# A change to a kernel

A Trainium2 kernel in Tile. Each change is traced through the code before it is run; then its result is given, and at the end why.

## The inputs

From the reference program:

~~~python
D_MODEL = 1024
BATCH = 1
SEQ = 2048
DEPTH = 1
DEC_BATCH = 8
DEC_SEQ = 16
PAST_LEN = 128
CHUNK = 64
GDN_HEADS = 4
GDN_HEAD_DIM = 128
GDN_WIDTH = GDN_HEADS * GDN_HEAD_DIM
SC_WIDTH = D_MODEL - GDN_WIDTH
GDN_CONV = 4
SC_CONV = 3
D_FF = -(-8 * D_MODEL // (3 * 256)) * 256
EPS = 1e-6
OFF_QKV = 3 * GDN_WIDTH
OFF_Z = OFF_QKV + GDN_WIDTH
OFF_B = OFF_Z + GDN_HEADS
OFF_A = OFF_B + GDN_HEADS
OFF_SB = OFF_A + SC_WIDTH
OFF_SC = OFF_SB + SC_WIDTH
IN_DIM = OFF_SC + SC_WIDTH
kernel_name = 'hybrid_gdn_shortconv_stream_step'
_drawn_inputs = setup_inputs
def setup_inputs(seed: int = 0) -> dict:
    key = jax.random.key(seed)
    ks = jax.random.split(key, 24)
    f32 = jnp.float32
    def nrm(k, shape, scale):
        return jax.random.normal(k, shape, f32) * scale
    def gain(k, shape):
        return 1.0 + 0.02 * jax.random.normal(k, shape, f32)
    dt = jnp.exp(jax.random.uniform(ks[9], (DEPTH, GDN_HEADS), f32, np.log(1e-3), np.log(1e-1)))
    return {
        'x_prompt': nrm(ks[0], (BATCH, SEQ, D_MODEL), 1.0),
        'x_sample': nrm(ks[1], (DEC_BATCH, DEC_SEQ, D_MODEL), 1.0),
        'cache_gdn_conv': nrm(ks[2], (DEPTH, DEC_BATCH, GDN_CONV - 1, 3 * GDN_WIDTH), 1.0),
        'state_gdn': nrm(ks[3], (DEPTH, DEC_BATCH, GDN_HEADS, GDN_HEAD_DIM, GDN_HEAD_DIM), 0.05),
        'cache_sc_conv': nrm(ks[4], (DEPTH, DEC_BATCH, SC_CONV - 1, SC_WIDTH), 1.0),
        'norm_mix_pre': gain(ks[5], (DEPTH, D_MODEL)),
        'w_in': nrm(ks[6], (DEPTH, D_MODEL, IN_DIM), D_MODEL ** -0.5),
        'conv_qkv_w': nrm(ks[7], (DEPTH, GDN_CONV, 3 * GDN_WIDTH), GDN_CONV ** -0.5),
        'a_log': jnp.log(jax.random.uniform(ks[8], (DEPTH, GDN_HEADS), f32, 1.0, 16.0)),
        'dt_bias': dt + jnp.log(-jnp.expm1(-dt)),
        'gdn_norm_w': gain(ks[10], (DEPTH, GDN_HEAD_DIM)),
        'conv_sc_w': nrm(ks[11], (DEPTH, SC_CONV, SC_WIDTH), SC_CONV ** -0.5),
        'w_o': nrm(ks[12], (DEPTH, D_MODEL, D_MODEL), D_MODEL ** -0.5),
        'norm_mix_post': gain(ks[13], (DEPTH, D_MODEL)),
        'norm_ffn_pre': gain(ks[14], (DEPTH, D_MODEL)),
        'w_gate': nrm(ks[15], (DEPTH, D_MODEL, D_FF), D_MODEL ** -0.5),
        'w_up': nrm(ks[16], (DEPTH, D_MODEL, D_FF), D_MODEL ** -0.5),
        'w_down': nrm(ks[17], (DEPTH, D_FF, D_MODEL), D_FF ** -0.5),
        'norm_ffn_post': gain(ks[18], (DEPTH, D_MODEL)),
    }
def setup_inputs(seed=0):
    import zlib
    import numpy as np
    out = dict(_drawn_inputs(seed))
    spreads = {}
    factors = {'gdn_norm_w': 5.744, 'norm_mix_post': 3.327, 'norm_ffn_pre': 3.429, 'norm_ffn_post': 5.037}
    for name, (base, spread) in spreads.items():
        noise = np.random.default_rng([zlib.crc32(name.encode()), seed]).standard_normal(out[name].shape)
        drawn = base * np.exp(spread * noise) if base else spread * noise
        out[name] = __import__('jax').numpy.asarray(drawn.astype(out[name].dtype))
    for name, factor in factors.items():
        out[name] = (out[name] * factor).astype(out[name].dtype)
    return out
~~~

## The kernel

This version passes the check below. Parts that the changes do not touch are left out, as marked.

~~~python
from contextlib import ExitStack
import numpy as np
import concourse.bass as bass
import concourse.tile as tile
from concourse import mybir
from concourse._compat import with_exitstack
F32 = mybir.dt.float32
F32R = mybir.dt.float32r
BF16 = mybir.dt.bfloat16
AF = mybir.ActivationFunctionType
ALU = mybir.AluOpType
PSUM = bass.MemoryType.PSUM
DRAM = bass.MemoryType.DRAM
P = 128
D = 1024
KD = D // P
# ... lines 17 to 23 left out
EPS = 1e-6
NEG = -1.0e30
GROUPS = [[0, 1, 2, 3], [4, 5, 6, 7], [8, 9, 10], [11, 12, 16], [13, 14, 15]]
PLACE = {t: (gi, i) for gi, g in enumerate(GROUPS) for i, t in enumerate(g)}
MAXT = max(len(g) for g in GROUPS)
# ... lines 29 to 49 left out
NDR = 4
# ... lines 51 to 67 left out
    same = (i[:, None] // LS) == (i[None, :] // LS)
# ... lines 69 to 100 left out
):
    nc = tc.nc
    V, A, G, T = nc.vector, nc.scalar, nc.gpsimd, nc.tensor
# ... lines 104 to 113 left out
    x2d = [dram.tile([P, D], F32, name=f"x2d{t}") for t in range(NT)]
# ... lines 115 to 125 left out
    def rstd(small, ss, n, scale, eps, tag):
        m = small.tile([P, n], F32, tag=tag[0] + "m", name=tag + "m")
        V.tensor_scalar(out=m, in0=ss, scalar1=scale, scalar2=eps, op0=ALU.mult, op1=ALU.add)
        r = small.tile([P, n], F32, tag=tag + "r", name=tag + "r")
        G.tensor_tensor(out=r, in0=m, in1=neghalf[:, :n], op=ALU.pow)
        return r
# ... lines 132 to 137 left out
    with ExitStack() as ph:
# ... lines 139 to 142 left out
        small = ph.enter_context(tc.tile_pool(name="small", bufs=2))
# ... lines 144 to 174 left out
        G.memset(ones_r.bitcast(F32), 1.0)
# ... lines 176 to 203 left out
        def x_rows_load(tiles, i, nx):
            if not i:
                nx["ss"] = small.tile([P, 2 * MAXT], F32, tag="xss", name="xss")
# ... lines 207 to 213 left out
        def x_rows(i, nx):
            for q, xt in enumerate(nx["xt"]):
                acc = nx["ss"][:, q * MAXT + i:q * MAXT + i + 1]
                with tc.issue_after(mark["A"].ins):
                    A.activation(xt, xt, AF.Square, accum_out=acc)
        def x_factors(tiles, nx):
            n = len(tiles)
            ss = nx["ss"]
            V.tensor_add(ss[:, :n], ss[:, :n], ss[:, MAXT:MAXT + n])
            nx["rg"] = diagonal(rstd(small, ss[:, :n], n, 1.0 / D, EPS, "x"), n)
# ... lines 224 to 240 left out
        def weights(j, gi):
# ... lines 242 to 244 left out
            if not (gi <= late or (gi == RAWG and j % 2)):
                wloads.append(nc.sync.dma_start(out=w2.bitcast(F32), in_=wsplit[j]))
                while stores:
                    stores.pop()()
# ... lines 249 to 251 left out
            for q in range(parts):
# ... lines 253 to 255 left out
                mark["rest"] = V.tensor_tensor(out=wl[:, c], in0=wr[:, c], in1=wh[:, c].bitcast(F32), op=ALU.subtract)
            wloads.append(wload)
            while stores and len(wloads) > 3:
                stores.pop(0)()
# ... lines 260 to 264 left out
        def fetch():
            if order:
                j, gi = order.pop(0)
# ... lines 268 to 283 left out
        def flush(ins=None):
            with tc.issue_after(ins.ins) if ins and held_silu else ExitStack():
                while held_silu:
                    held_silu.pop(0)()
        def segments(flat, pc, o, n):
            return flat[:, pc + o:pc + o + NS * n].rearrange("p (s x) -> p s x", s=NS)
        def conv_qkv(tiles, ci, ps, dst, rb):
# ... lines 291 to 297 left out
            G.tensor_copy(R[:, 0:3], hist[:, ci, :])
            evacuate(R[:, 3:3 + pc], ps[:, :pc], rb, 0, pc)
            G.tensor_copy(hist[:, ci, :], R[:, pc:pc + 3])
# ... lines 301 to 311 left out
            mark["V"] = taps(acc[:, :f], lambda d: R[:, d:d + f], w, 4)
# ... lines 313 to 324 left out
        def sumsq(ps, n, ss, h):
            sq = cp.tile([P, W1], F32, tag="cs", name="sq")
            A.activation(sq[:, :n * P], ps[:, :n * P], AF.Square)
            V.tensor_reduce(out=ss[:, :4 * n].rearrange("p (t h) -> p h t", h=H)[:, h], in_=sq[:, :n * P].rearrange("p (t d) -> p t d", d=P),
# ... lines 329 to 331 left out
        def finish_block(j, ps, g):
            tiles, n, rb = g["tiles"], g["n"], g["rb"]
# ... lines 334 to 376 left out
            if kind == "H":
# ... lines 378 to 381 left out
                G.tensor_copy(u[:, 0:2], shist[:, h, :])
                V.tensor_mul(u[:, 2:2 + pc], cs[:, :pc], ps[:, :pc])
                G.tensor_copy(shist[:, h, :], u[:, pc:pc + 2])
# ... lines 385 to 391 left out
                mark["V"] = taps(acc[:, :f], lambda d: u[:, d:d + f], w, 3)
            if kind == "B":
                acc = g["acc"]
                last = h == 3 and g["gi"] + 1 == len(GROUPS)
                yo = wk.tile([P, W1], F32, tag="ye", name="yo") if last else cp.tile([P, W1], F32, tag="cs", name="yo")
# ... lines 397 to 401 left out
                if last:
# ... lines 403 to 499 left out
        def key_norms(g):
            m = 4 * g["n"]
            ssk, c2, rt = g["ssk"], sm("c2"), sm("rt")
            V.tensor_scalar_add(ssk[:, :m], ssk[:, :m], EPS)
            G.tensor_tensor(out=rt[:, :m], in0=ssk[:, :m], in1=half[:, :m], op=ALU.pow)
# ... lines 505 to 520 left out
        def solve_load(g):
# ... lines 522 to 527 left out
            if n < MAXT:
                G.memset(pk, 0.0)
            if g["npr"] < n:
                G.memset(U[:, g["npr"]], 0.0)
# ... lines 532 to 552 left out
        def level_a(g):
            n, npr, ud, td = g["n"], g["npr"], g["ud"], g["td"]
            ps = bank()
            for i in range(npr):
                for h in range(H):
                    q = (4 * i + h) * 32
                    for b in (0, 64):
                        r1, r2 = slice(b, b + 32), slice(b + 32, b + 64)
                        T.matmul(ps[r2, q:q + 32], AU[r1, i, h, r2], td[r1, i, h, :], start=True, stop=True)
# ... lines 562 to 572 left out
        def level_b(g):
            npr, ud, xs = g["npr"], g["ud"], g["xs"]
            ps = bank()
            for i in range(npr):
                for h in range(H):
                    q = (4 * i + h) * 32
                    for b in (0, 64):
                        r1, r2 = slice(b, b + 32), slice(b + 32, b + 64)
                        T.matmul(ps[r2, q:q + 32], ud[r2, i, h, :], xs[r2, i, h, 0:32], start=True, stop=True)
                        T.matmul(ps[r1, q:q + 32], xs[r2, i, h, 0:32], ud[r2, i, h, :], start=True, stop=True)
            p4 = lambda r: ps[r, 0:128 * npr].rearrange("p (t h c) -> p t h c", t=npr, h=H)
            for b in (0, 64):
                r1, r2 = slice(b, b + 32), slice(b + 32, b + 64)
                V.tensor_scalar_mul(U[r1, :npr, :, r2], p4(r1), -1.0)
                if b == 0:
                    V.tensor_scalar_mul(AU[r2, :npr, :, r1], p4(r2), -1.0)
            G.memset(AU[0:32, :npr, :, 32:64], 0.0)
# ... lines 590 to 616 left out
        def out_norm(g, i, o):
# ... lines 618 to 621 left out
            V.tensor_scalar(out=e, in0=g["ssq"][:, 4 * i:4 * i + 4], scalar1=EPS, scalar2=P * P * EPS, op0=ALU.add, op1=ALU.mult)
            V.tensor_add(e, e, sso)
            f = rstd(small, e, H, 1.0 / P, 0.0, "of")
# ... lines 625 to 633 left out
                nc.scalar.dma_start(out=mixo[g["tiles"][i]], in_=ot)
            else:
                last_stores.append((mixo[g["tiles"][i]], ot))
# ... lines 637 to 683 left out
        def sample_start(g, i):
# ... lines 685 to 687 left out
            G.memset(kz, 0.0)
            G.memset(qz, 0.0)
            kl = AU[:, MAXT - 1]
            G.tensor_tensor(out=kl, in0=g["kt"][:, :, i, :], in1=bc(g["tl"][:, 4 * i:4 * i + 4]), op=ALU.mult)
            smp.update(kz=kz, qz=qz, kl=kl, neG=g["neG"][:, 4 * i:4 * i + 4], r=g["vt"][:, :, MAXT - 1], yt=[q[:, W1 - P:] for q in g["qT"]],
                       o=g["sz"][:, :, W1 - P:], ye=g["dt"][:, MAXT - 1, 0:2], pair=pair)
        def sample_head(g, i, h):
# ... lines 695 to 699 left out
            for z, src in ((kz, g["kT"][h]), (qz, g["qT"][h])):
                z2, s2 = (a.rearrange("p (j x) -> p j x", j=NS // 2) for a in (z, src[:, c]))
                for e in range(2):
                    G.tensor_copy(z2[:, :, 48 * e:48 * e + LS], s2[:, :, LS * e:LS * e + LS])
# ... lines 704 to 815 left out
        tiles = GROUPS[0]
# ... lines 817 to 821 left out
        G.memset(idle.bitcast(F32), 0.0)
# ... lines 823 to 833 left out
        for k, raw in enumerate(raws):
# ... lines 835 to 839 left out
            with tc.issue_after(mark["cast"].ins), tc.issue_after(mark["rest"].ins):
# ... lines 841 to 846 left out
                if k in (3, 7):
                    sq = sqs.pop()
                    squared = V.tensor_add(sqs[-1][:, :c], sqs[-1][:, :c], sq[:, :c])
                if k == 7:
                    sq = sqs.pop()
# ... lines 852 to 861 left out
        rx = rstd(small, psn[:, :2 * n].rearrange("p (t c) -> p t c", c=2)[:, :, 0], n, 1.0 / D, EPS, "x")
# ... lines 863 to 874 left out
        G.memset(hist, 0.0)
        G.memset(shist, 0.0)
# ... lines 877 to 886 left out
        G.memset(U, 0.0)
# ... lines 888 to 895 left out
        for gi, tiles in enumerate(GROUPS):
# ... lines 897 to 904 left out
            for slot, j in enumerate(SEQS[min(gi, 2)]):
                jj, *w = pending.pop(0)
# ... lines 907 to 909 left out
                for s, ks in enumerate((range(0, 3), range(3, 6), range(6, 8))):
# ... lines 911 to 922 left out
                    for f in events.pop(3 * slot + s, ()):
# ... lines 924 to 942 left out
        gpost = op.tile([P, D], F32, name="gpost")
        ojunk = op.tile([P, 512], BF16, name="ojunk")
        spare = [op.tile([P, D], F32, tag="hx", name="hx"), op.tile([P, KD, P], F32, tag="ht", name="ht"),
                 oa.tile([P, KD, P], F32, tag="mr", name="mr")]
        wo = {k: [oa.tile([P, D], F32R, name=f"{nm}{k}") for nm in ("woh", "wol")] for k in reversed(range(KD))}
# ... lines 948 to 955 left out
        for k in range(KD):
# ... lines 957 to 962 left out
            else:
                wr = op.tile([P, D], F32, tag="xo", name="wor", bufs=2)
# ... lines 965 to 972 left out
        def o_load(t):
# ... lines 974 to 980 left out
            xt = op.tile([P, D], F32, tag="xo", name="xo", bufs=2)
# ... lines 982 to 984 left out
        def o_tile(t):
            mr, xt = rows_in.pop(t)
            halves_m = [mix_split(mr[kh]) if t else ready_m[kh] for kh in range(2)]
            if t + 1 < NT:
                rows_in[t + 1] = o_load(t + 1)
            pss = [psd.tile([P, 512], F32, tag="d", name="dbank"), tbank()]
            for kh in range(2):
                mh, ml = halves_m[kh]
                for j in range(4):
                    k = 4 * kh + j
                    for ci, (m_, w_) in enumerate(((mh, woh), (mh, wol), (ml, woh))):
                        for n in range(2):
                            T.matmul(pss[n], m_[:, j, :], w_[k][:, n * 512:(n + 1) * 512],
                                     start=(k == 0 and ci == 0), stop=(k == KD - 1 and ci == 2))
            ss = op.tile([P, 4], F32, tag="oss", name="oss", bufs=2)
            for n in range(2):
                A.activation(ojunk, pss[n], AF.Square, accum_out=ss[:, n:n + 1])
            V.tensor_add(ss[:, 0:1], ss[:, 0:1], ss[:, 1:2])
            r = rstd(op, ss[:, 0:1], 1, 1.0 / D, EPS, "ox")
            for n in range(2):
                c = slice(n * 512, (n + 1) * 512)
                V.scalar_tensor_tensor(pss[n], pss[n], r, gpost[:, c], op0=ALU.mult, op1=ALU.mult)
                omark["V"] = V.tensor_add(xt[:, c], xt[:, c], pss[n])
            nc.scalar.dma_start(out=x2d[t], in_=xt)
            if t + 1 < NT:
                o_rows(t, xt, ss)
            else:
                omark["last"] = lambda: o_rows(t, xt, ss)
        def o_rows(t, xt, ss):
            for n in range(2):
                omark["A"] = A.activation(ojunk, xt[:, n * 512:(n + 1) * 512], AF.Square, accum_out=ss[:, 2 + n:3 + n])
            V.tensor_add(ss[:, 2:3], ss[:, 2:3], ss[:, 3:4])
            r = rstd(op, ss[:, 2:3], 1, 1.0 / D, EPS, "oy")
            hx = op.tile([P, D], F32, tag="hx", name="hx") if t else spare[0]
            V.tensor_scalar_mul(hx, xt, r)
            ht = op.tile([P, KD, P], F32, tag="ht", name="ht") if t else spare[1]
            for n in range(2):
                ps = pft.tile([P, 512], F32, tag="t", name="ftbank")
                for q in range(4):
                    k = 4 * n + q
                    T.transpose(ps[:, q * P:(q + 1) * P], hx[:, k * P:(k + 1) * P], ident)
                V.tensor_mul(ht[:, 4 * n:4 * n + 4, :], ps.rearrange("p (k c) -> p k c", k=4),
                             g_ffn[:, 4 * n:4 * n + 4].unsqueeze(2).broadcast_to([P, 4, P]))
            gi, i = FPLACE[t]
            nc.scalar.dma_start(out=hTd[gi][:, :, i * P:(i + 1) * P], in_=ht)
        for t in range(O_SPLIT):
            o_tile(t)
    nbank = [0]
    def fbank():
        i = nbank[0] % 8
        nbank[0] += 1
        pool, tag = (pft, "t") if i < 8 - NPD - NPT else (pst, "t") if i < 8 - NPD else (psd, "d")
        return pool.tile([P, 512], F32, tag=tag, name="fbank")
    dring, dprep, cast, wl = {}, [], [], []
    SUMS = ("sA", "sB", "sC", "sD")
    SUMF = range(12, 20, 2)
    def down_chunk(ch):
        c = len(FCHUNKS[ch]) // 2
        def load(q):
            r = []
            for f in (FCHUNKS[ch][2 * q], FCHUNKS[ch][2 * q + 1]):
                t = dr.tile([P, D], F32, tag="dr", name="dr", bufs=4)
                with tc.issue_after(wl[0].ins) if not dring else ExitStack():
                    nc.sync.dma_start(out=t, in_=w_dn[f])
                r += [t[:, :512], t[:, 512:]]
            return r
        def part(i, q):
            b11, b12, b21, b22 = raw[q]
            if i == 1:
                V.tensor_sub(b11, b12, b11)
            elif i == 2:
                V.tensor_sub(b12, b22, b12)
            elif i == 3:
                V.tensor_sub(b11, b22, b11)
            elif i == 5:
                V.tensor_sub(b11, b11, b21)
            v = (b11, b11, b12, b11, b21, b11, b22)[i]
            n = len(dring)
            m = n % NDW
            if NDR <= m < NDR + 2:
                w = [ks.tile([P, 512], F32R, tag=nm, name=nm) for nm in SUMS[2 * (m - NDR):2 * (m - NDR) + 2]]
            else:
                pool, b = (dr, NDR) if m < NDR else (da, NDQ) if m < NDR + 2 + NDQ else (dn, NDW - NDR - 2 - NDQ)
                w = pool.tile([P, 2, 512], F32R, tag="dw", name="dw", bufs=b)
# ... lines 1069 to 1075 stand in the diff
        for lo in range(0, c, 2):
            qs = range(lo, min(lo + 2, c))
            for q in qs:
                raw[q] = load(q)
                yield
            for i in range(7):
                for q in qs:
                    part(i, q)
                    yield
    def prep_step(n):
        for _ in range(n):
            if dprep:
                try:
                    next(dprep[0])
                except StopIteration:
                    dprep.pop(0)
    dorder = range(len(FCHUNKS))
    late = ctx.enter_context(ExitStack())
    KH = KD // 2
    PARTS = ("B11", "T3", "T1", "T2", "B21", "T4", "B22")
    HW = max(len(g) for g in FGROUPS) * P // 2
    with ExitStack() as ph:
        ks = ctx.enter_context(tc.tile_pool(name="ks", bufs=1, reuse_waits="tile"))
        fp = ph.enter_context(tc.tile_pool(name="fp", bufs=1, reuse_waits="tile"))
        def ffn_load(gi, fs):
            hw = len(FGROUPS[gi]) * P // 2
            for k in range(KD):
                h = fs.tile([P, 2 * HW], F32, tag="h", name="fh", bufs=KD)
                nc.sync.dma_start(out=h[:, :2 * hw], in_=hTd[gi][:, k, :])
                yield h
        def blocks(gi, hs, k):
            hw = len(FGROUPS[gi]) * P // 2
            return hs[k][:, :hw], hs[k][:, hw:2 * hw], hs[KH + k][:, :hw], hs[KH + k][:, hw:2 * hw]
        def ffn_sums(gi, hs, fs, sums=None, ks=range(KH)):
            hw = len(FGROUPS[gi]) * P // 2
            t3, t2 = sums or ([], [])
            for k in ks:
                b11, b12, b21, b22 = blocks(gi, hs, k)
                t3.append(fs.tile([P, HW], F32, tag="t3", name="ft3", bufs=KH)[:, :hw])
                V.tensor_sub(t3[k], b22, b12)
                V.tensor_sub(b12, b12, b11)
                t2.append(fs.tile([P, HW], F32, tag="t2", name="ft2", bufs=KH)[:, :hw])
                V.tensor_sub(t2[k], b22, b12)
            return t3, t2
        def ffn_prep(gi, hs, sums=None, fs=None):
            hw = len(FGROUPS[gi]) * P // 2
            t3, t2 = sums or ([], [blocks(gi, hs, k)[1] for k in range(KH)])
            X = {nm: ([], []) for nm in PARTS}
            for nm in PARTS:
                for k in range(KH):
                    b11, b12, b21, b22 = blocks(gi, hs, k)
                    if nm == "T3" and not sums:
                        t3.append(ks.tile([P, 512], F32R, tag=SUMS[k], name="ft3").bitcast(F32)[:, :hw])
                        V.tensor_sub(t3[k], b22, b12)
                    elif nm == "T1" and not sums:
                        V.tensor_sub(b12, b12, b11)
                    elif nm == "T2" and not sums:
                        V.tensor_sub(b12, b22, b12)
                    elif nm == "T4":
                        V.tensor_sub(t2[k], b21, t2[k])
                    v = t3[k] if nm == "T3" else {"B11": b11, "B21": b21, "B22": b22, "T1": b12}.get(nm, t2[k])
                    h = fp.tile([P, HW], F32R, tag=f"xh{nm}{k}", name="xh")
                    l = fp.tile([P, HW], F32R, tag=f"xl{nm}{k}", name="xl")
                    A.copy(h[:, :hw], v)
                    V.tensor_sub(l[:, :hw], v, h[:, :hw].bitcast(F32))
                    X[nm][0].append(h)
                    X[nm][1].append(l)
                yield X
        with tc.tile_pool(name="fs", bufs=1, reuse_waits="tile") as fs:
            hload = ffn_load(0, fs)
            hs = [next(hload) for _ in range(KH)]
            o_tile(O_SPLIT)
            hs += hload
            prep = ffn_prep(0, hs, fs=fs)
            for i in range(len(PARTS)):
                with tc.issue_after(omark["A"].ins), tc.issue_after(omark["V"].ins):
                    hid = next(prep)
                if i + 1 < len(PARTS):
                    o_tile(O_SPLIT + 1 + i)
        fe = ph.enter_context(tc.tile_pool(name="fe", bufs=1, reuse_waits="tile"))
# ... lines 1156 to 1160 left out
        def gu_weights(gi, f):
            pool = fb if (gi * NF + f) % 2 else fe
            rg = pool.tile([P, D], F32, tag="rg", name="rg")
            ru = pool.tile([P, D], F32, tag="ru", name="ru")
            a11, a12, a21, a22 = rg[:, :512], rg[:, 512:], ru[:, :512], ru[:, 512:]
            e0 = V if gi else G
# ... lines 1167 to 1181 left out
            for i, (v, e) in enumerate(((a11, e0), (s[2], V), (s[0], G), (s[1], V), (a12, e0), (a22, e0), (s[3], V))):
# ... lines 1183 to 1193 left out
        def ffetch(n=7):
            if n == 7 and not forder:
                return
            if not fpend or len(fpend[-1][2]) == 7:
                gi, f = forder.pop(0)
# ... lines 1199 to 1201 left out
        def product(ps, w, b, first):
            wh, wl = w
            bh, bl = b
            hw = ps.shape[-1]
            for k in range(KH):
                c = slice(k * P, (k + 1) * P)
                for ci, (w_, b_) in enumerate(((wh, bh), (wh, bl), (wl, bh))):
                    T.matmul(ps, w_[:, c], b_[k][:, :hw], start=(first and k == 0 and ci == 0),
                             stop=(k == KH - 1 and ci == 2), skip_group_check=not first)
        def gu_start(gi, f, X):
            hw = len(FGROUPS[gi]) * P // 2
            g_, f_, W, _ = fpend[0]
            assert (g_, f_) == (gi, f)
            banks = [fbank()[:, :hw] for _ in range(4)]
            for b, w, nm in zip(banks, W, ("B11", "T3", "T1", "T2")):
                product(b, w, X[nm], True)
            return banks
        for t in range(O_SPLIT + len(PARTS), NT):
            if t == NT - 1:
                ffetch(NWE)
            o_tile(t)
        ps_a.close()
        fb = ph.enter_context(tc.tile_pool(name="fb", bufs=1, reuse_waits="tile"))
        side = ExitStack()
        ffetch(7 - NWE)
        def gate_up(gi, f, X, banks):
            n = len(FGROUPS[gi])
            hw = n * P // 2
            g_, f_, W, _ = fpend.pop(0)
            def ct(nm):
                return fb.tile([P, HW], F32, tag=nm, name=nm)[:, :hw]
            w = dict(zip(("A12", "A22", "S4"), W[4:]))
            b1, b3, b4, b2 = banks
            s1, s7, s5 = ct("m1"), ct("m7"), ct("m5")
            A.copy(s1, b1)
            A.copy(s7, b3)
            ins = A.copy(s5, b4)
            with tc.issue_after(ins.ins):
                while fstores:
                    nc.scalar.dma_start(**fstores.pop(0))
            product(b1, w["A12"], X["B21"], False)
            product(b3, w["A22"], X["T4"], False)
            product(b4, w["S4"], X["B22"], False)
            ffetch()
            u2 = ct("u2")
            V.tensor_add(u2, s1, b2)
            (V if gi else G).tensor_tensor(out=s7, in0=s7, in1=s5, op=ALU.add)
            sg0 = ct("m5")
            A.activation(sg0, b1, AF.Silu)
            c21, c12 = ct("c21"), ct("c12")
            V.tensor_add(c21, u2, b3)
            (V if gi else G).tensor_tensor(out=s7, in0=s7, in1=u2, op=ALU.add)
            V.tensor_add(c12, u2, b4)
            gmark["A"] = A.activation(c12, c12, AF.Silu)
            ch, kk = FCH[f]
            q, c = kk // 2, len(FCHUNKS[ch]) // 2
            if kk % 2 == 0:
                a11 = fb.tile([P, HW], F32, tag="a11", name="a11", bufs=2)
                a21 = fb.tile([P, HW], F32, tag="a21", name="a21", bufs=2)
                held[gi] = a11, a21
                v1, v2 = a11[:, :hw], a21[:, :hw]
            else:
                a11, a21 = held[gi]
                pt = fb.tile([P, 6, HW], F32, tag="pt", name="pt")
                v1, v2 = pt[:, 3, :hw], pt[:, 4, :hw]
            V.tensor_mul(v1, c21, sg0)
            gmark["V"] = V.tensor_mul(v2, s7, c12)
            if n % 2:
                for vi, v in enumerate((v1, v2)):
                    fstores.append(dict(out=lastd[ch][:, kk % 2, q, vi * 64:vi * 64 + 64], in_=v[:, hw - 64:hw]))
            if kk % 2:
                a11, a21, a12, a22 = a11[:, :hw], a21[:, :hw], v1, v2
                V.tensor_add(pt[:, 0, :hw], a21, a22)
                V.tensor_sub(pt[:, 1, :hw], a11, a21)
                V.tensor_sub(pt[:, 2, :hw], pt[:, 0, :hw], a11)
                V.tensor_sub(pt[:, 5, :hw], pt[:, 2, :hw], a12)
                for j in range(n // 2):
                    fstores.append(dict(out=partd[gi][ch][j, :, 1:7, q, :], in_=pt[:, :, j * P:(j + 1) * P]))
            else:
                fstores.append(dict(out=partd[gi][ch][:, :, 0, q, :].rearrange("j p c -> p j c"),
# ... lines 1282 to 1288 stand in the diff
                *_, hid = ffn_prep(gi, hs, t3)
            for f in range(NF):
                gate_up(gi, f, hid, gu_start(gi, f, hid))
                if (gi, f) == (0, 0):
                    omark["last"]()
                    ps_o.close()
                    fd = side.enter_context(tc.tile_pool(name="fd", bufs=1, reuse_waits="tile", side="right"))
                if f == 3 and gi + 1 < len(FGROUPS):
                    hload, hs = ffn_load(gi + 1, fd), []
                if gi + 1 < len(FGROUPS):
                    if 4 <= f < 4 + KD:
                        with tc.issue_after(wl[0].ins):
                            hs.append(next(hload))
                    if f in SUMF:
                        with tc.issue_after(gmark["V"].ins):
                            t3 = ffn_sums(gi + 1, hs, fd, t3 if f > SUMF[0] else None, [SUMF.index(f)])
                elif f == 2:
                    side.close()
                    dr = late.enter_context(tc.tile_pool(name="dr", bufs=1, reuse_waits="tile", side="right"))
                    c = len(FCHUNKS[0]) // 2
                    a = dr.tile([P, 2, c * P], F32, tag="ar0", name="ar0")
                    with tc.issue_after(wl[0].ins):
                        nc.sync.dma_start(out=a, in_=partd[0][0][0, :, 0:2].rearrange("p i q c -> p i (q c)"))
                    first_parts = [dr.tile([P, 2, c * P], F32R, name=f"as0{i}") for i in range(3)]
                elif f == 4:
                    with tc.issue_after(gmark["A"].ins), tc.issue_after(gmark["V"].ins):
                        for i, b in enumerate(first_parts[:2]):
                            A.copy(b[:, 0], a[:, i])
                            V.tensor_sub(b[:, 1], a[:, i], b[:, 0].bitcast(F32))
                    a = dr.tile([P, 2, c * P], F32, tag="ar0", name="ar0")
                    with tc.issue_after(wl[0].ins):
                        nc.sync.dma_start(out=a[:, 0], in_=partd[0][0][1, :, 0].rearrange("p q c -> p (q c)"))
                    dprep += [down_chunk(ch) for ch in dorder]
                    prep_step(1)
                elif f == 7:
                    with tc.issue_after(gmark["A"].ins), tc.issue_after(gmark["V"].ins):
                        b = first_parts[2]
                        A.copy(b[:, 0], a[:, 0])
                        V.tensor_sub(b[:, 1], a[:, 0], b[:, 0].bitcast(F32))
                    prep_step(1)
                elif 10 <= f < 12 + NDR:
                    with tc.issue_after(gmark["A"].ins), tc.issue_after(gmark["V"].ins):
                        prep_step(1)
    with ExitStack() as ph:
        da = ph.enter_context(tc.tile_pool(name="da", bufs=1, reuse_waits="tile"))
        dn = ph.enter_context(tc.tile_pool(name="dn", bufs=1, reuse_waits="tile"))
        MC = max(len(c) for c in FCHUNKS)
        def acc_add(dst, ps, eng=V):
            if eng is V:
                V.tensor_add(dst, dst, ps)
            else:
                G.tensor_tensor(out=dst, in0=dst, in1=ps, op=ALU.add)
        def rows(u):
            gi, j = u
            g, hw = FGROUPS[gi][0] * P, len(FGROUPS[gi]) * P // 2
            n = P if j < len(FGROUPS[gi]) // 2 else 64
            return [(g + j * P, n), (g + hw + j * P, n)]
        yr = y.rearrange("t p d -> (t p) d")
        def load_x2(xt, p0, r0, n):
            while n:
                t, o = divmod(r0, P)
                m = min(n, P - o)
                nc.sync.dma_start(out=xt[p0:p0 + m], in_=x2d[t][o:o + m])
                p0, r0, n = p0 + m, r0 + m, n - m
        def split(v, e, first=False):
            n = v.shape[-1]
            a = da.tile([P, 2, MC * P // 2], F32R, tag="as", name="as", bufs=NDA)
            ins = A.copy(a[:, 0, :n], v)
            if first:
                cast[:] = [ins]
            e.tensor_tensor(out=a[:, 1, :n], in0=v, in1=a[:, 0, :n].bitcast(F32), op=ALU.subtract)
            return a
        def load_parts(src, lo, hi):
            n = src.shape[-2] * P
            a = da.tile([P, 4 * MC * P // 2], F32, tag="ar", name="ar", bufs=3)
            a = a[:, :(hi - lo) * n].rearrange("p (i c) -> p i c", c=n)
            nc.sync.dma_start(out=a, in_=src[:, lo:hi].rearrange("p i q c -> p i (q c)"))
            return [a[:, i] for i in range(hi - lo)]
        def product(ps, ch, a, i, start):
            c = len(FCHUNKS[ch]) // 2
            while (ch, i, c - 1) not in dring:
                prep_step(1)
            for q in range(c):
                w = dring[ch, i, q]
                for ci, (x_, y_) in enumerate(((0, 0), (0, 1), (1, 0))):
                    T.matmul(ps, a[:, x_, q * P:(q + 1) * P], w[y_], start=(start and q == 0 and ci == 0),
                             stop=(q == c - 1 and ci == 2), skip_group_check=True)
        def finish(v, places, tail=False, hold=False):
            m = dr.tile([P, D], F32, tag="dr", name="xm", bufs=4).rearrange("p (h c) -> p h c", h=2) if tail else None
            m = [m[:, h] for h in range(2)] if tail else v
            xt = dr.tile([P, D], F32, tag="dr", name="xr", bufs=4)
            for p0, (r0, n) in places:
                load_x2(xt, p0, r0, n)
            ss = dn.tile([P, 2], F32, tag="ss2", name="fss2", bufs=2)
            for h in range(2):
                A.activation(junk, v[h], AF.Square, accum_out=ss[:, h:h + 1])
# ... lines 1385 to 1391 stand in the diff
            def rest(h, ins=None):
                c = slice(512 * h, 512 * h + 512)
                with tc.issue_after(ins.ins) if ins else ExitStack():
                    ins = V.scalar_tensor_tensor(xt[:, c], m[h], r, xt[:, c], op0=ALU.mult, op1=ALU.add)
                for p0, (r0, n) in places:
                    (nc.scalar if (tail or hold) and not h else nc.sync).dma_start(out=yr[r0:r0 + n, c], in_=xt[p0:p0 + n, c])
                return ins
# ... lines 1399 to 1408 stand in the diff
            else:
                acc_add(dst, ps)
        def down_pair(ch, u, last):
            gi, j = u
            c = len(FCHUNKS[ch]) // 2
            end = ch == len(FCHUNKS) - 1
            src = partd[gi][ch][j]
            duo = pairs.index(u) < 2
            ready = first_parts[:2] if (ch, u) == (0, pairs[0]) else first_parts[2:] if (ch, u) == (0, pairs[1]) else []
            if duo:
                parts = ready + load_parts(src, len(ready), 7 if len(ready) == 2 else 4)
                yield
            else:
                parts = load_parts(src, 0, 2) + load_parts(src, 2, 4)
            if u == pairs[1] and not ch or u != pairs[1] and ch or not duo:
                parts += load_parts(src, 4, 7)
            if u not in acc:
                acc[u] = dn.tile([P, 4, 512], F32, name=f"acc{gi}_{j}")
            a1, a3, a2, a4 = (acc[u][:, i] for i in range(4))
            b1, b2, b3, b4 = (fbank() for _ in range(4))
            for i, (b, mid, dst) in enumerate(((b1, True, a4), (b2, True, a4), (b3, True, a4), (b4, True, a4),
                                               (b1, False, a1), (b2, False, a2), (b3, False, a3))):
                if i == 3 and len(parts) == 4:
                    parts += load_parts(src, 4, 7)
                e = V if i in ((0,) if end else (0, 3)) or (duo and not ch and len(ready) < 2) else G
                product(b, ch, ready[i] if i < len(ready) else split(parts[i], e, duo and not ch), i, mid)
                if dst is a4 and i:
                    acc_add(a4, b)
                else:
                    evac(dst, b, ch)
                if last:
                    prep_step(c)
                if duo:
                    yield
            if end:
# ... lines 1444 to 1450 stand in the diff
            src = lastd[ch]
            a1, a2 = load_parts(src, 0, 2)
            if u not in acc:
                acc[u] = [dn.tile([P, 512], F32, name=f"accs{h}") for h in range(2)]
            c1, c2 = acc[u]
            b1, b2 = fbank(), fbank()
            a1, a2 = split(a1, V), split(a2, V)
            product(b1, ch, a1, 0, True)
            product(b2, ch, a1, 1, True)
            evac(c2, b1, ch)
            product(b1, ch, a2, 4, False)
            product(b2, ch, a2, 6, False)
            end = ch == len(FCHUNKS) - 1
            with tc.high_priority() if end else ExitStack():
                evac(c1, b1, ch)
                acc_add(c2, b2)
            if end:
                r1, r2 = rows(u)
                finish(acc[u], [(0, r1), (64, r2)], True)
        pairs = [(gi, j) for gi, g in enumerate(FGROUPS) for j in range(len(g) // 2)]
        single = (len(FGROUPS) - 1, len(FGROUPS[-1]) // 2)
        acc, held_rows = {}, []
        for ch, chunk in enumerate(FCHUNKS):
            end = ch == len(FCHUNKS) - 1
            if ch == 2:
                gpo = dn.tile([P, D], F32, name="gpo")
                nc.sync.dma_start(out=gpo, in_=rows_[1].partition_broadcast(P))
                junk = dn.tile([P, 512], BF16, name="junkd")
            spare = 0 if end else NDW - 7 * (len(chunk) // 2) + 2
            duo = [down_pair(ch, u, False) for u in pairs[:2]]
            for i in (0, 1, 0, 0, 1, 1) + (0, 1) * 5 if not ch else (0, 1) * 8:
                next(duo[i])
            for d in duo:
                next(d, None)
            cast.clear()
            if not end:
                down_single(ch, single)
            for k, u in enumerate(pairs[2:], 2):
                for _ in down_pair(ch, u, k == len(pairs) - 1):
                    pass
                if k <= 6:
                    prep_step(spare * (k - 1) // 5 - spare * (k - 2) // 5)
            if end:
                down_single(ch, single)
def pack(i):
    f = {k: np.asarray(v) for k, v in i.items()}
    a = {}
    a["x"] = np.concatenate([f["x_prompt"].reshape(16, P, D), f["x_sample"].reshape(1, P, D)])
    xt = a["x"].reshape(NT * P, D).T.reshape(KD, P, NT * P)
    a["xT"] = np.concatenate([xt[:, :, t * P:(t + 1) * P] for g in GROUPS for t in g], axis=2)
    a["xs0"] = a["xT"][:, :, :len(GROUPS[0]) * P]
    w = f["w_in"][0]
    off = {"q": 0, "k": 512, "v": 1024, "z": 1536, "B": 2056, "C": 2568, "H": 3080}
    order = [("k", h) for h in range(4)] + [("v", h) for h in range(4)] + [("q", h) for h in range(4)]
    order += [("z", h) for h in range(4)]
    for b in range(4):
        order += [("C", b), ("H", b), ("B", b)]
    a["w_in"] = np.stack([w[:, off[c] + P * b:off[c] + P * (b + 1)].reshape(KD, P, P).transpose(1, 0, 2) for c, b in order])
    w_ba = w[:, 2048:2056].reshape(KD, P, 8).transpose(1, 0, 2)
    a["w_o"] = f["w_o"][0].reshape(KD, P, D)
    gu = np.stack([f["w_gate"][0], f["w_up"][0]])
    a["w_gu"] = gu.reshape(2, KD, P, NF, P).transpose(3, 0, 2, 1, 4)
    a["w_dn"] = f["w_down"][0].reshape(NF, P, D)
    conv_w = f["conv_qkv_w"][0].reshape(4, 12, P).transpose(2, 1, 0)
    sc_w = f["conv_sc_w"][0].reshape(3, 4, P).transpose(2, 1, 0)
    gates = np.zeros((P, 6), np.float32)
    gates[:, 0:4] = f["a_log"].reshape(1, 4)
    gates[:16, 4] = ([-1.0] * 4 + [1.0] * 4) * 2
    gates[4:8, 5] = f["dt_bias"].reshape(4)
    a["cache_c"] = f["cache_gdn_conv"][0].reshape(NS, 3, 12, P).transpose(3, 2, 0, 1)
    a["cache_s"] = f["cache_sc_conv"][0].reshape(NS, 2, 4, P).transpose(3, 2, 0, 1)
    a["state"] = f["state_gdn"][0]
    a["vecs"] = np.concatenate([f["norm_mix_pre"][0].reshape(KD, P).T, f["norm_ffn_pre"][0].reshape(KD, P).T,
                                f["gdn_norm_w"][0].reshape(1, P).T, conv_w.reshape(P, 48), sc_w.reshape(P, 12),
                                w_ba.reshape(P, 64), gates], axis=1)
    a["rows"] = np.concatenate([f["norm_mix_post"], f["norm_ffn_post"]])
    a["consts"] = shape_constants()
    return {k: np.ascontiguousarray(v) for k, v in a.items()}
_OUTS = [("y", (NT, P, D)), ("conv_p", (P, 12, 3)), ("sc_p", (P, 4, 2)), ("state_p", (P, H, P)),
         ("conv_s", (P, 12, NS, 3)), ("sc_s", (P, 4, NS, 2)), ("state_s", (NS, H, P, P))]
def kernel(**inputs):
# ... lines 1532 to 1544 left out
    return (
        o["y"][:16].reshape(1, 2048, D),
        o["y"][16].reshape(8, 16, D),
# ... lines 1548 to 1554 left out
~~~

## The check

Each version is built for the chip and then run in the instruction-level simulator with its race detector on. The run must end, and the outputs must be finite and agree with the reference within bounds. A version can fail by a data race, a semaphore race, a deadlock, NaN or inf, wrong values, a read of memory that it has not written, or a refusal by the build. The simulator fills memory that was never written with NaN and refuses most reads of bytes that still belong to an earlier tile. Tile gives a tile its slot at its first write; tiles of one tag take their slots in the order in which the code first writes them, while other ready work may be reordered; a deadlock over slots is found when the kernel is built.

## Change 1, to the kernel above

~~~diff
--- before.py
+++ after.py
@@ -1069,7 +1069,7 @@
                 w = [w[:, 0], w[:, 1]]
             with tc.issue_after(cast[0].ins) if cast else ExitStack():
                 A.copy(w[0], v)
-            e = V if n % 3 == 2 else G
+            e = V if n % 3 == 2 or (NDR + 2 <= n < 14 and n % 3) else G
             e.tensor_tensor(out=w[1], in0=v, in1=w[0].bitcast(F32), op=ALU.subtract)
             dring[ch, i, q] = w
         raw = {}
@@ -1282,7 +1282,7 @@
                                     in_=v1[:, :n // 2 * P].rearrange("p (j c) -> p j c", c=P)))
             if gi + 1 == len(FGROUPS) and f + 1 == NF:
                 while fstores:
-                    nc.sync.dma_start(**fstores.pop(0))
+                    nc.scalar.dma_start(**fstores.pop(0))
         held, first_parts, gmark, fstores = {}, [], {}, []
         for gi in range(len(FGROUPS)):
             if gi:
@@ -1385,7 +1385,7 @@
                 if tail:
                     ins = V.tensor_mul(m[h], v[h], gpo[:, 512 * h:512 * h + 512])
             V.tensor_add(ss[:, 0:1], ss[:, 0:1], ss[:, 1:2])
-            r = rstd(dn, ss[:, 0:1], 1, 1.0 / D, EPS, "f3" if tail else "f2")
+            r = rstd(dn, ss[:, 0:1], 1, 1.0 / D, EPS, "f3" if tail else "f4" if held_rows else "f2")
             if not tail:
                 for h in range(2):
                     ins = V.tensor_mul(v[h], v[h], gpo[:, 512 * h:512 * h + 512])
@@ -1399,10 +1399,13 @@
             if hold:
                 held_rows.append(rest)
                 return
+            if tail:
+                ins = held_rows[0](0, ins)
             for h in range(2):
-                if tail:
-                    held_rows[0](h, ins)
-                ins = rest(h)
+                ins = rest(h, ins if tail else None)
+            if tail:
+                for q, h in ((0, 1), (1, 0), (1, 1)):
+                    ins = held_rows[q](h, ins)
         def evac(dst, ps, ch):
             if ch == 0:
                 A.copy(dst, ps)
@@ -1444,7 +1447,7 @@
                 V.tensor_sub(a2, a4, a2)
                 V.tensor_sub(a3, a4, a3)
                 r1, r2 = rows(u)
-                finish((a1, a3), [(0, r1)])
+                finish((a1, a3), [(0, r1)], hold=last)
                 finish((a2, a4), [(0, r2)], hold=last)
             yield
         def down_single(ch, u):
~~~

### Trace

1. Hunks in the diff's order.
 - Hunk 1, `part`: the residual subtract into `w[1]` moves from G to V for some n in 6 to 13. It touches the weight tiles in tag "dw".
 - Hunk 2, end of `gate_up` for the last group and last f: the remaining `fstores` leave on `nc.scalar` instead of `nc.sync`. It touches `partd` and `lastd` in DRAM, and `pt` as the source.
 - Hunk 3, `finish`: the `rstd` tag becomes "f4" when `held_rows` is not empty, giving a new [P,1] tag "f4r" in `dn`.
 - Hunk 4, end of `finish`: the order in which the tail and held halves are emitted, with `issue_after` edges between them.
 - Hunk 5, `down_pair`: the first `finish` of the last pair is held as well, so two rows are held instead of one. It touches tag "dr" (bufs=4) and the tags of `r` and `ss`.

2. Hunk 1, which n move. NDR is 4, so the range is 6 <= n < 14. n=6: 6%3=0, stays on G. n=7: remainder 1, now on V. n=8: remainder 2, already on V. n=9 and 12 stay on G; n=10 and 13 move to V; n=11 was on V. Three instructions move: 7, 10, 13. `n = len(dring)` counts every split across all chunks, so this happens once.
 Is the operand set legal on V? `in0=v` is a [P,512] F32 slice of a "dr" tile, `in1=w[0].bitcast(F32)` and `out=w[1]` are in SBUF, all starting at partition 0. No PSUM and no differing start quadrants are involved. The same form with F32R output runs on V for n=8. Both forms are an fp32 subtract, and the result should not depend on the engine beyond that.

3. Hunk 1, order. `A.copy(w[0], v)` is the writer of `w[0]` and, for a "dw" tile, its first write, so A still gives the slot. The subtract needs only that copy and v. A later `part` overwrites raw in place, for example `V.tensor_sub(b11, b22, b11)` at i=3 after the parts i=0 and 1 read b11. That write-after-read is now V after V for n=7, whose b11 is overwritten at i=5, and Tile orders the access through its history in either case.
 Could a V instruction stand in front of what it waits for? The A copy may be placed after `cast[0]`, the copy in `split`. That copy reads a part that a DMA loaded, and needs no later V work. The subtract does not precede it in dependence, and the scheduler orders by readiness. No cycle is printed.

4. Hunk 2. `fstores.pop(0)` holds dicts with `out=` and `in_=` alone, and `gate_up` already issues the same kind through `nc.scalar.dma_start(**fstores.pop(0))`. The last f ends with `kk` odd or even; either way the sources are written by V (`pt`, v1, v2). The ACT queue then waits on V, whose inputs `sg0` and `c12` come from A instructions issued earlier in program order. So ACT does not wait on itself.
 Is the DRAM read later ordered? `load_parts` reads `partd[gi][ch][j]` on `nc.sync`. The Trainium skill's DMA page says that two DMAs on one queue are not ordered anyway and that the completion semaphore must be waited for. So the old same-queue placement gave nothing, and the wait must come from Tile's tracking of `partd`. The line creating `partd` is left out; `x2d` next to it comes from `dram.tile`. Earlier stores on ACT with loads on SP already depend on that tracking. Neither queue feature (cast, transpose) is in use.

5. Hunk 3 with hunk 5: lifetimes of `r`. In the last pair with `end`, `last` is true for k == len(pairs)-1 alone, so `held_rows` is empty before it. First call `finish((a1, a3), ..., hold=last)`: tag "f2", so "f2r". It is appended, and the call returns. Second call: `held_rows` has one element, so "f4r". The tail: "f3r".
 With bufs=1 in `dn`, a second "f2r" would have had to wait for the held reader, which itself comes after the tail. The three distinct tags remove that wait. The `m` tile inside `rstd` is `tag[0] + "m"` = "fm" for all three, but its reader, the G `pow`, is emitted inside the same `rstd`, so the next "fm" waits for only that.
 `ss` has tag "ss2", bufs=2: three tiles, each last read by `rstd`'s first instruction. The third takes the first's slot after it is read. It closes.
 Growth: one [P,1] F32 tile, a few dozen bytes with padding; the pool total cannot be formed from the printed lines.

6. Hunk 5, slots of "dr" with bufs=4. First writes in code order: xr(a1,a3) by its load, xr(a2,a4) by its load, then in the tail xr by `load_x2`, then xm by `V.tensor_mul(m[h], ...)`. That is four tiles live together: the two held xr are read only by the held `rest` calls after xm is written. Four slots, four tiles.
 Is a fifth first write of this tag waiting to come? The other users are `load(q)` in `down_chunk` and the `xr` of earlier pairs. For the end chunk, the duo pairs run `product` for all i, which forces `(ch, i, c-1)` into `dring`, so every load of the last chunk precedes them. `dorder` has no chunk after it, so `prep_step(c)` under `last` finds only an exhausted generator. Earlier xr tiles are not held, and their readers were emitted in their own `finish`. The fifth does not exist, and the four fit exactly.

7. The held data. `rest` closes over its own call's `xt`, `m`, `r` and `places`. For the held calls `m = v`, so m[0], m[1] are a1, a3 and then a2, a4, in the `acc{gi}_{j}` tile with its own name, never rewritten after the in-place `V.tensor_mul(v[h], v[h], gpo...)`. The second finish multiplies a2 and a4 only, disjoint from a1 and a3. `down_single` writes `accs0` and `accs1`. Nothing overwrites the held values.

8. Hunk 4 by hand. Tail: `ins` is the second `V.tensor_mul`. `held_rows[0](0, ins)` does a1 with columns 0 to 511 and returns a V instruction. Then `rest(0, ins)`, `rest(1, ins)`, then (0,1), (1,0), (1,1). All four held halves and both tail halves appear once. For a non-tail, non-held call `rest(h, None)` gives the earlier no-edge path; `None` selects `ExitStack()`.
 Can the edges make a cycle? Each runs from an earlier traced V instruction to a later one, and each STT needs xt, m, r traced before. Slots of xt and m are already taken, so no allocation hangs on these STTs. The reads of `r` in "f2r" and "f4r" have their writers before them.
 Stores: `places` give [(0, r1)], [(0, r2)] with n=P for the pair, and 64-row halves for the tail; y rows are disjoint, columns split by h. `(tail or hold) and not h` still picks nc.scalar or nc.sync, both HWDGE. Each store reads xt after its STT, tracked as a tile access.

9. Weighing. No fault was met. The riskiest access is the pair of held xr tiles together with the tail's xr and xm in tag "dr"; `bufs=4` holds exactly these four, and "f4" keeps the held `r` apart from "f2". Remaining doubt lies in the unseen declarations of `partd` and the space in `dn`. The forecast is a pass.

Verdict before the run: it passes the check (chance of passing: 90 in 100).

### Result

The version passed the check.

## Why change 1 passed

A near version deadlocked:

~~~text
DeadlockException: Deadlock detected!
Tile f2r_24895 (needed by I-24896, InstTensorTensor from kernel.py::130) is waiting for a slot of tag 'f2r' (without tag= or offset=, a tile's tag is its name) of pool 'dn' (bufs=1); all of that tag's slots are held by f2r_24882.
Tile f3m_24958 (needed by I-24959, InstTensorScalarPtr from kernel.py::128) is waiting for a slot of tag 'fm' of pool 'dn' (bufs=1); all of that tag's slots are held by f2m_24893.
If the tiles on a line above must be live at the same time, raise bufs= for their tag or give some of them another tag.
  line 1544, in kernel: with tile.TileContext(nc, schedule_with_timeline_sim=TLS) as tc:
~~~

From that version to this one:

~~~diff
--- before.py
+++ after.py
@@ -1386,5 +1386,5 @@
                     ins = V.tensor_mul(m[h], v[h], gpo[:, 512 * h:512 * h + 512])
             V.tensor_add(ss[:, 0:1], ss[:, 0:1], ss[:, 1:2])
-            r = rstd(dn, ss[:, 0:1], 1, 1.0 / D, EPS, "f3" if tail else "f2")
+            r = rstd(dn, ss[:, 0:1], 1, 1.0 / D, EPS, "f3" if tail else "f4" if held_rows else "f2")
             if not tail:
                 for h in range(2):
~~~

The place most likely to break is the `r` tile in `dn`. With `hold=last` on both `finish` calls of the last pair, two `r` tiles stay live until their `rest` closures run. The line that keeps this right is `"f3" if tail else "f4" if held_rows else "f2"`. `held_rows` is empty at the first call and has one entry at the second, so the two use `f2r` and `f4r`.

The near version differs by that line alone. There the second call's `pow` (I-24896) needs an `f2r` slot still held by f2r_24882. The first row's last reader is `held_rows[0](1, ...)`, which the hunk's loop puts, by `issue_after` on V, behind the tail's `rest(1, ins)`. That reads the tail's `r`, whose `f3m` waits for an `fm` slot held by f2m_24893, and that tile's reader is the blocked `pow`. The circle closes on itself, as the two message lines say. The rule, from the message: tiles of one tag live at once need more `bufs` or separate tags.

In the kernel before the change only the second row was held, so one `f2r` slot sufficed. The other slot limit, `dr` with `bufs=4`, exactly fits the two held `xr`, the tail's `xr` and `xm`.

On a chip. No chip run of this version is shown, and a pass in the simulator leaves that open.

The trace in hindsight. Step 5 decided it: it saw that a second `f2r` "would have had to wait for the held reader, which itself comes after the tail", and the near version's message names that very tag. Its remark that the next "fm" waits only for the `pow` also fits: once the `pow` can run, `fm` frees. Step 6 counts four `dr` tiles against four slots, which recounts correctly, and step 2's moved n of 7, 10 and 13 are right. Step 1 assumes the tag "dw" for n 6 to 13, which rests on `NDW`, not printed. Step 4 rests on the unprinted `partd`. The pass settles, for the simulator, the doubts about `partd` and the space in `dn`.

To carry over. When a change defers the readers of a per-call tile behind later calls, count how many tiles of each tag are live together against `bufs`, and check whether the deferred reader is ordered behind an instruction that needs the same slot.
